# A change to a kernel

A Trainium2 kernel in Tile for eight cores. Each change is traced through the code before it is run; then its result is given, and at the end why.

## The inputs

From the reference program:

~~~python
D_MODEL = 1024
BATCH = 1
SEQ = 2048
DEPTH = 1
CHUNK = 64
EPS = 1e-6
HEAD_DV = 64
MIX_W = D_MODEL
RET_W = MIX_W // 4
GLA_W = MIX_W // 4
HG_W = MIX_W - RET_W - GLA_W
RET_HEADS = RET_W // HEAD_DV
HG_HEADS = HG_W // HEAD_DV
GLA_HEADS = GLA_W // HEAD_DV
RET_DK = 64
HG_DK = 64
GLA_DK = HEAD_DV // 2
RET_KW = RET_HEADS * RET_DK
HG_FD = HG_HEADS * HG_DK
GLA_KW = GLA_HEADS * GLA_DK
GLA_RANK = 16
GLA_GATE_NORM = 16.0
ROPE_BASE = 10000.0
D_FF = 256 * ((8 * D_MODEL // 3 + 255) // 256)
CONV_W = 3
IN_SIZES = (RET_KW, RET_KW, RET_W, RET_W,
            HG_FD, HG_FD, HG_W, HG_W,
            GLA_KW, GLA_KW, GLA_W, GLA_W, GLA_RANK)
N_IN = sum(IN_SIZES)
kernel_name = "hybrid_ret_hgrn2_gla_convffn_adaln"
_drawn_inputs = setup_float32
def setup_float32(seed: int = 0) -> dict:
    key = jax.random.key(0)
    ks = jax.random.split(key, 15)
    f32 = jnp.float32
    def nrm(k, shape, s):
        return jax.random.normal(k, shape, f32) * s
    return {
        "x": nrm(ks[0], (BATCH, SEQ, D_MODEL), 1.0),
        "c": nrm(ks[1], (BATCH, D_MODEL), 1.0),
        "w_in": nrm(ks[2], (DEPTH, D_MODEL, N_IN), D_MODEL ** -0.5),
        "w_gla_up": nrm(ks[3], (DEPTH, GLA_RANK, GLA_KW), GLA_RANK ** -0.5),
        "b_gla": nrm(ks[4], (DEPTH, GLA_KW), 0.01),
        "lb_logits": nrm(ks[5], (DEPTH, HG_FD), 0.5),
        "head_gain": 1.0 + nrm(ks[6], (DEPTH, MIX_W), 0.02),
        "w_out": nrm(ks[7], (DEPTH, MIX_W, D_MODEL), MIX_W ** -0.5),
        "w_ada": nrm(ks[8], (DEPTH, D_MODEL, 6 * D_MODEL), 0.5 * D_MODEL ** -0.5),
        "b_ada": nrm(ks[9], (DEPTH, 6 * D_MODEL), 0.01),
        "w_up": nrm(ks[10], (DEPTH, D_MODEL, 2 * D_FF), D_MODEL ** -0.5),
        "conv_w": nrm(ks[11], (DEPTH, CONV_W, 2 * D_FF), CONV_W ** -0.5),
        "conv_b": nrm(ks[12], (DEPTH, 2 * D_FF), 0.01),
        "w_down": nrm(ks[13], (DEPTH, D_FF, D_MODEL), D_FF ** -0.5),
        "final_gain": 1.0 + nrm(ks[14], (D_MODEL,), 0.02),
    }
def setup_float32(seed=0):
    import zlib
    import numpy as np
    out = dict(_drawn_inputs(seed))
    spreads = {}
    factors = {'b_gla': 25.135,
     'head_gain': 71.122,
     'b_ada': 4.607,
     'conv_b': 106.994,
     'final_gain': 22.307}
    for name, (base, spread) in spreads.items():
        noise = np.random.default_rng([zlib.crc32(name.encode()), seed]).standard_normal(out[name].shape)
        drawn = base * np.exp(spread * noise) if base else spread * noise
        out[name] = __import__('jax').numpy.asarray(drawn.astype(out[name].dtype))
    for name, factor in factors.items():
        out[name] = (out[name] * factor).astype(out[name].dtype)
    return out
def setup_inputs():
    return {k: jnp.asarray(v).astype(jnp.bfloat16) for k, v in setup_float32(0).items()}
~~~

## The kernel

This version passes the check below. Parts that the changes do not touch are left out, as marked.

~~~python
import numpy as np
import ml_dtypes
import concourse.bass as bass
import concourse.tile as tile
from contextlib import ExitStack
from concourse import mybir
from concourse.libnrt import PhysicalAddress, logical_to_physical_core_id
from concourse.kernels.custom_comms.operand import get_peer_info
BF = mybir.dt.bfloat16
F32 = mybir.dt.float32
U16 = mybir.dt.uint16
ACT = mybir.ActivationFunctionType
ALU = mybir.AluOpType
GROUPS = [list(range(8))]
P = 128
T = 256
KT = 8
DFF = 2816
EPS = 1e-6
LOGF_FLOOR = -28.0 * float(np.log(2.0))
LEVELS = (8, 16, 32, 64, 128)
def input_shard_spec():
    return {"x": (None, ("core_a", "core_b", "hbm"), None)}
def _bf(a):
    return np.ascontiguousarray(a).astype(ml_dtypes.bfloat16)
def _tables():
    i = np.arange(P)
    ident = np.eye(P)
# ... lines 29 to 58 left out
    wt = np.zeros((8, P, 40), np.float32)
# ... lines 60 to 70 left out
def kernel(tc, ins, outs):
    ET = mybir.EngineType
    with tc.manual_schedule(engines={ET.PE, ET.Activation, ET.DVE, ET.Pool, ET.SP}):
        _kernel(tc, ins, outs)
def _kernel(tc, ins, outs):
# ... lines 76 to 87 left out
    SYNC = mybir.DependencyInfo(mybir.DependencyClass.Sync, mybir.DependencyReason.DATA)
    with ExitStack() as es:
        cp = es.enter_context(tc.sbuf_pool(name="cp", bufs=1))
# ... lines 91 to 97 left out
        def st(shape, dt, name, tag=None):
            return cur[0].tile(shape, dt, name=name, tag=tag or name)
        def ct(shape, dt, name):
            return cp.tile(shape, dt, name=name)
        def mm(name="mmb"):
            return ps[0].tile([P, 512], F32, name=name, tag="mm")
        def acc(name="accb"):
            return ps[0].tile([P, 512], F32, name=name, tag="acc")
        def quad(name="quad"):
            return ps[0].tile([P, 4, 512], F32, name=name, tag="quad", bufs=1)
        V = nc.vector
        A = nc.scalar
        G = nc.gpsimd
        PE = nc.tensor
        S = nc.sync
        def matmul(o, l, r, start=True, stop=True, **kw):
            return PE.matmul(o, lhsT=l, rhs=r, start=start, stop=stop, **kw)
        def wchunk(name):
            return wp.tile([P, KT, 512], BF, name=name, tag="w")
        def flat(ap):
            return ap.rearrange("p a t -> p (a t)")
        def open_collective(dst):
            ces = ExitStack()
            cc = ces.enter_context(tc.collective(replica_groups=GROUPS, shared_outs=[dst], sems=1))
            return ces, cc
        def send_all(ces, cc, dst, src, pat="R p f -> S p R f"):
            (recv,) = cc.sems
            inc = cc.remote_dma_broadcast_einops(dst, src, remote_sem=recv, repeat=pat)
            cc.wait_inc(recv, inc, acquire=[dst])
            ces.close()
            return cc.last_trigger
# ... lines 129 to 135 left out
        A.dma_start(out=sm[0:8, :], in_=ins["c"][0, :].rearrange("(r p) -> r p", p=P))
        A.dma_start(out=cb[:, 0:128], in_=cbf_d[:, 0:128])
        A.dma_start(out=xt[:, 1, :], in_=xsrc[1])
# ... lines 139 to 141 left out
        G.dma_start(out=sm[8:56, :], in_=ins["b_ada"][0, :].rearrange("(r p) -> r p", p=P))
        G.dma_start(out=sm[56:64, :], in_=ins["head_gain"][0, :].rearrange("(r p) -> r p", p=P))
        G.dma_start(out=sm[64:65, :], in_=ins["b_gla"][0:1, :])
        gup = st([16, P], BF, "gup")
        G.dma_start(out=gup[:], in_=ins["w_gla_up"][0, :, :])
        def load_cols(dst, src, c0, n, eng=S):
            return eng.dma_start(out=dst, in_=src[0, :, c0:c0 + n].rearrange("(k p) c -> p k c", p=P))
        walow = st([P, KT, 16], BF, "walow")
        wc = []
        def load_chunk(parts):
            w = wchunk(f"wc{len(wc)}")
            ds = [load_cols(w[:, :, d0:d0 + n], w_in, c0, n) for (d0, c0, n) in parts]
            wc.append(w)
            return ds[0]
        ident = cb[:, 0:128]
# ... lines 157 to 174 left out
        V.tensor_copy(out=ctx_[:], in_=cpsb[:, 0:8])
        A.activation(out=cex[:], in_=cpsb[:, 0:8], func=ACT.Exp, scale=-1.0)
        V.tensor_scalar(out=cex[:], in0=cex[:], scalar1=1.0, scalar2=None, op0=ALU.add)
        V.reciprocal(out=cex[:], in_=cex[:])
        V.tensor_tensor(out=cact[:], in0=ctx_[:], in1=cex[:], op=ALU.mult)
        def mod_slice(wad, n, name):
            pt = mm()
            for c in range(n):
                for k in range(KT):
                    matmul(pt[:, c:c + 1], wad[:, k, c * P:(c + 1) * P], cact[:, k:k + 1], k == 0, k == KT - 1)
            sl = st([P, n], F32, name)
            V.tensor_copy(out=sl[:], in_=pt[:, 0:n])
            return sl
        def warm(n):
            b = mm("warm")
            for _ in range(n):
                matmul(b[:, 0:P], ident, ident)
        sq_j = st([P, 1024], BF, "sq_j", "sj")
# ... lines 193 to 195 left out
        def rstd(dst, a, b):
            V.tensor_scalar(out=dst, in0=b, scalar1=1.0 / 1024, scalar2=EPS, op0=ALU.mult, op1=ALU.add)
            A.activation(out=dst, in_=a, func=ACT.Ln, scale=1.0 / 1024, bias=dst)
            A.activation(out=dst, in_=dst, func=ACT.Exp, scale=-0.5)
# ... lines 200 to 210 left out
        V.tensor_scalar(out=xn[:, 1, :], in0=xt[:, 1, :], scalar1=rsx[:, 1:2], scalar2=None, op0=ALU.mult)
        rot = st([P, 4, 2, T], BF, "rot", "tc")
        wt = ct([P, 40], F32, "wt")
        masks = st([P, 320], U16, "masks")
        first = load_cols(wc[0][:, :, 256:512], w_in, 1792, 256)
        tc.add_manual_dep(first.ins, trigA.ins.name, SYNC, reason="the exchange goes first")
# ... lines 217 to 223 left out
        load_chunk([(0, 0, 512)])
        S.dma_start(out=wt[:], in_=wt_d[bass.ds(pid, 1), :, :].rearrange("a p c -> p (a c)"))
        S.dma_start(out=masks[:], in_=masks_d[:, :])
        wadB = wchunk("wadB")
# ... lines 228 to 231 left out
        for hf in range(2):
            w = wchunk(f"wo{hf}")
            load_cols(w[:], w_out, hf * 512, 512)
            wo.append(w)
        cvr = ct([88, 2, P], BF, "cvr")
        cwv = ins["conv_w"][0, :, :].rearrange("t (f p) -> t f p", p=P)
        S.dma_start(out=cvr[0:44, 0, :], in_=cwv[0])
        S.dma_start(out=cvr[44:88, 0, :], in_=cwv[1])
        S.dma_start(out=cvr[0:44, 1, :], in_=cwv[2])
        S.dma_start(out=cvr[44:88, 1, :], in_=ins["conv_b"][0, :].rearrange("(f p) -> f p", p=P))
        fg = ct([P, 1024], BF, "fg")
        S.dma_start(out=fg[:], in_=ins["final_gain"][:].partition_broadcast(P))
        A.preload_act_table_set("softplus")
        def warm_q(n):
            b = quad("warmq")
            for _ in range(n):
                matmul(b[:, 0, 0:P], ident, ident)
        smp = quad("smp")
        smpb = smp[:, 0, :].bitcast(BF)
        PE.transpose(smpb[:, 0:65], sm[0:65, :], ident[0:65, 0:65])
        par = ct([P, 65], F32, "par")
        V.tensor_copy(out=par[:], in_=smpb[:, 0:65])
        bada = ct([P, 48], F32, "bada")
        V.tensor_copy(out=bada[:], in_=par[:, 8:56])
        V.tensor_scalar(out=bada[:, 8:16], in0=par[:, 16:24], scalar1=1.0, scalar2=None, op0=ALU.add)
        V.tensor_scalar(out=bada[:, 32:40], in0=par[:, 40:48], scalar1=1.0, scalar2=None, op0=ALU.add)
        hgain = par[:, 56:64]
        nbg = st([P, 1], F32, "nbg")
        V.tensor_scalar(out=nbg[:], in0=par[:, 64:65], scalar1=-1.0, scalar2=None, op0=ALU.mult)
        xpb = [mm()[:].bitcast(BF).rearrange("p (k t) -> p k t", k=2 * 2, t=T) for _ in range(4)]
        for t in range(2):
            for k in range(KT):
                PE.transpose(xpb[k // 2][:, k % 2, t * P:(t + 1) * P], xn[:, t, k * P:(k + 1) * P], ident)
        warm_q(8)
        modA = st([P, 16], F32, "modA")
        V.tensor_tensor(out=modA[:], in0=mallA[:].rearrange("p r c -> p (r c)"), in1=bada[:, 0:16], op=ALU.add)
        hT = st([P, KT, T], BF, "hT", "hT")
        for k in (0, 2, 1, 3, 4, 6, 5, 7):
            if k % 4 < 2:
                V.tensor_scalar(out=hT[:, k, :], in0=xpb[k // 2][:, k % 2, :], scalar1=modA[:, 8 + k:9 + k], scalar2=modA[:, k:k + 1], op0=ALU.mult, op1=ALU.add)
            else:
                A.activation(out=hT[:, k, :], in_=xpb[k // 2][:, k % 2, :], func=ACT.Identity, scale=modA[:, 8 + k:9 + k], bias=modA[:, k:k + 1])
        def projT(bank, half, w, c0, m=P):
            for k in range(KT):
                matmul(bank[0:m, half * T:half * T + T], w[:, k, c0:c0 + m], hT[:, k, :], k == 0, k == KT - 1)
        def proj2(w, c0):
            b = mm()
            projT(b, 0, w, c0)
            projT(b, 1, w, c0 + P)
            return b
        WHF, WA, WHQ, WHI, WV, WR, WG, WHG = wc
        sp = st([P, 5, T], F32, "sp", "ta")
# ... lines 284 to 298 left out
        for i in range(2):
            b = proj2(WHF, i * 256)
            cs = slice(2 * i, 2 * i + 2)
            A.activation(out=flat(sp[:, cs, :]), in_=b[:], func=ACT.Softplus, scale=-1.0)
            A.activation(out=flat(sz[:, cs, :]), in_=b[:], func=ACT.Softplus)
            V.tensor_scalar(out=lf[:, cs, :], in0=sp[:, cs, :], scalar1=-1.0, scalar2=LOGF_FLOOR, op0=ALU.mult, op1=ALU.max)
            for t in range(2 * i, 2 * i + 2):
                V.tensor_tensor_scan(out=cum[:, t, :], data0=onec[:], data1=lf[:, t, :], initial=0.0, op0=ALU.mult, op1=ALU.add)
        b_al = mm()
        projT(b_al, 0, walow, 0, 16)
        al = st([16, T], BF, "al")
        V.tensor_copy(out=al[:], in_=b_al[0:16, 0:T])
        b = proj2(WA, 0)
        V.tensor_copy(out=qt[:, 4, :], in_=b[:, 0:T])
        V.tensor_scalar(out=kt[:, 4, :], in0=b[:, T:2 * T], scalar1=float(32.0 ** -0.5), scalar2=None, op0=ALU.mult)
        b = mm()
        matmul(b[:, 0:T], gup[:], al[:])
        A.activation(out=sp[:, 4, :], in_=b[:, 0:T], func=ACT.Softplus, scale=-1.0, bias=nbg[:])
        A.preload_act_table_set("natural_log_exp_and_others")
        V.tensor_scalar(out=lf[:, 4, :], in0=sp[:, 4, :], scalar1=-1.0 / 16, scalar2=LOGF_FLOOR, op0=ALU.mult, op1=ALU.max)
        V.tensor_tensor_scan(out=cum[:, 4, :], data0=onec[:], data1=lf[:, 4, :], initial=0.0, op0=ALU.mult, op1=ALU.add)
        x2s = cp.tile([P, 5 * T], F32, name="dbase", tag="x2")
        def diff(w, ref, eng, nm, d=None):
            d = dp.tile([P, 5 * T], F32, name="dd" + nm, tag="dd", bufs=3) if d is None else d
            cv = cum[:].rearrange("p a (b w) -> p (a b) w", w=w)
            eng.tensor_tensor(out=d[:].rearrange("p (b w) -> p b w", w=w), in0=cv, in1=cv[:, :, ref:ref + 1].to_broadcast([P, 5 * T // w, w]), op=ALU.subtract)
            return d
        def etile():
            return dp.tile([P, 5 * T], BF, name="ee", tag="ee", bufs=2)
        A.activation(out=flat(kt[:, 0:4, :]), in_=flat(sz[:]), func=ACT.Exp, scale=-1.0)
        d_lv = {}
        d_end = diff(T, T - 1, G, "e")
# ... lines 331 to 333 left out
        def gated_q(i):
            b = proj2(WHQ, i * 256)
            sg = dp.tile([P, 512], F32, name="qsg", tag=f"t{i + 1}", bufs=1)
            A.activation(out=sg[:], in_=b[:], func=ACT.Exp, scale=-1.0)
            A.activation(out=sg[:], in_=sg[:], func=ACT.Ln, bias=onef[:])
            A.activation(out=sg[:], in_=sg[:], func=ACT.Exp, scale=-1.0)
            return b, sg
        def gated_q2(i, b, sg):
            V.tensor_tensor(out=flat(qt[:, 2 * i:2 * i + 2, :]), in0=b[:], in1=sg[:], op=ALU.mult)
        gq0 = gated_q(0)
        gated_q2(0, *gq0)
        e = etile()
        A.activation(out=e[:], in_=d_end[:], func=ACT.Exp, scale=-1.0)
        V.tensor_tensor(out=flat(kd[:, 2:7, :]), in0=kflat, in1=e[:], op=ALU.mult)
        gq1 = gated_q(1)
        e = etile()
        A.activation(out=e[:], in_=d_base[:], func=ACT.Exp, scale=-1.0)
        gated_q2(1, *gq1)
        kb = st([P, 5, T], BF, "kb")
        V.tensor_tensor(out=flat(kb[:]), in0=kflat, in1=e[:], op=ALU.mult)
        e = etile()
        A.activation(out=e[:], in_=d_base[:], func=ACT.Exp)
        qb = st([P, 5, T], BF, "qb", "te")
        V.tensor_tensor(out=flat(qb[:]), in0=qflat, in1=e[:], op=ALU.mult)
        d_lv[128] = diff(256, 127, G, "128")
        vt = st([P, 2, 1024], BF, "vt")
        def values(t):
            b = mm()
            for k in range(KT):
                matmul(b[:], hT[:, k, t * P:(t + 1) * P], WHI[:, k, :], k == 0, k == KT - 1)
            A.copy(out=vt[:, t, 256:768], in_=b[:])
        def values2(t):
            b = mm()
            for k in range(KT):
                matmul(b[:], hT[:, k, t * P:(t + 1) * P], WV[:, k, :], k == 0, k == KT - 1)
            eng = (lambda **kw_: V.tensor_copy(**kw_)) if t else (lambda **kw_: A.copy(**kw_))
            eng(out=vt[:, t, 0:256], in_=b[:, 0:256])
            eng(out=vt[:, t, 768:1024], in_=b[:, 256:512])
        xl = {}
        def level(h):
            d = d_lv[h]
            e = etile()
            x_ = st([P, 5, T], BF, f"xl{h}", {8: "ta", 64: "tb"}.get(h))
            dv = d[:].rearrange("p (b o w) -> p b o w", o=2, w=h)
            ev = e[:].rearrange("p (b o w) -> p b o w", o=2, w=h)
            xv = x_[:].rearrange("p a (b o w) -> p (a b) o w", o=2, w=h)
            for o, sc, src in ((0, -1.0, kflat), (1, 1.0, qflat)):
                A.activation(out=ev[:, :, o, :], in_=dv[:, :, o, :], func=ACT.Exp, scale=sc)
                sv = src.rearrange("p (b o w) -> p b o w", o=2, w=h)
                V.tensor_tensor(out=xv[:, :, o, :], in0=sv[:, :, o, :], in1=ev[:, :, o, :], op=ALU.mult)
            xl[h] = x_
        def halves(hd):
            return slice(64 * hd, 64 * hd + 64)
        mb = masks[:, 0:128]
        mlv = {8: masks[:, 128:192], 16: masks[:, 192:256], 32: masks[:, 256:320]}
        def merge_level(dst, src, h, nh):
            dv = dst.rearrange("p a t (b o w) -> p (a t) b o w", o=2, w=h)[:, :, :, 1, :]
            sv = src.rearrange("p (a b w) -> p a b w", a=nh * 2, w=h)
            if h <= 32:
                m = mlv[h].rearrange("p (b w) -> p b w", w=h).unsqueeze(1).to_broadcast([P, nh * 2, 64 // h, h])
                V.copy_predicated(out=dv, mask=m, data=sv)
            else:
                A.copy(out=dv[0:64, :, 0, :], in_=sv[0:64, :, 0, :])
        def oddcols(x_, pp, a, t, h):
            return x_[pp, a, t * P:(t + 1) * P].rearrange("p (b o w) -> p b o w", o=2, w=h)[:, :, 1, :]
        def ret_scores(hd):
            pp = halves(hd)
            b = mm()
            bv = b[:].rearrange("p (a t c) -> p a t c", a=2, t=2)
            for a in range(2):
                for t in range(2):
                    matmul(bv[:, a, t, :], kd[pp, a, t * P:(t + 1) * P], qi[pp, a, t * P:(t + 1) * P])
            V.tensor_tensor(out=sd[0][:, 2 * hd:2 * hd + 2, :, :].rearrange("p a t c -> p (a t) c"),
                            in0=b[:].rearrange("p (a c) -> p a c", c=P), in1=causal.unsqueeze(1).to_broadcast([P, 4, P]), op=ALU.mult)
            b = mm()
            for a in range(2):
                matmul(b[:, a * P:(a + 1) * P], kd[pp, a, 0:P], qi[pp, a, P:T])
            A.copy(out=flat(sx[0][:, 2 * hd:2 * hd + 2, :]), in_=b[:, 0:256])
        def hg_base():
            q = quad("hgb")
            for hd in range(2):
                pp = halves(hd)
                for ta in range(4):
                    for t in range(2):
                        i = 2 * ta + t
                        matmul(q[:, 2 * hd + i // 4, (i % 4) * P:(i % 4 + 1) * P], kb[pp, ta, t * P:(t + 1) * P], qb[pp, ta, t * P:(t + 1) * P])
            for hd in range(2):
                V.copy_predicated(out=sd[1 + hd][:].rearrange("p a t c -> p (a t) c"),
                                  mask=mb.unsqueeze(1).to_broadcast([P, 8, P]),
                                  data=q[:, 2 * hd:2 * hd + 2, :].rearrange("p n (a c) -> p (n a) c", c=P))
        def hg_level(h):
            for hd in range(2):
                pp = halves(hd)
                b = mm()
                for a in range(4):
                    for t in range(2):
                        matmul(b[:, (2 * a + t) * 64:(2 * a + t + 1) * 64], xl[h][pp, a, t * P:(t + 1) * P], oddcols(xl[h], pp, a, t, h))
                merge_level(sd[1 + hd][:], b[:], h, 4)
        def hg_x():
            for hd in range(2):
                pp = halves(hd)
                b = mm()
                for a in range(4):
                    matmul(b[:, a * P:(a + 1) * P], xl[128][pp, a, 0:P], xl[128][pp, a, P:T])
                A.copy(out=flat(sx[1 + hd][:]), in_=b[:])
        def gla_base():
            q = quad("glb")
            for hd in range(4):
                pp = slice(32 * hd, 32 * hd + 32)
                for t in range(2):
                    matmul(q[:, hd, t * 256:t * 256 + P], kb[pp, 4, t * P:(t + 1) * P], qb[pp, 4, t * P:(t + 1) * P], tile_position=(32 * hd, 0))
                matmul(q[:, hd, 128:256], xl[128][pp, 4, 0:P], xl[128][pp, 4, P:T], tile_position=(32 * hd, 0))
            qv = q[:].rearrange("p a (t c) -> p (a t) c", t=2)
            V.copy_predicated(out=sd[3][:].rearrange("p a t c -> p (a t) c"), mask=mb.unsqueeze(1).to_broadcast([P, 8, P]), data=qv[:, :, 0:P])
            A.copy(out=sx[3][:], in_=q[:, :, 128:256])
        def gla_levels():
            q = quad("gll")
            for hd in range(4):
                pp = slice(32 * hd, 32 * hd + 32)
                for li, h in enumerate((8, 16, 32, 64)):
                    for t in range(2):
                        matmul(q[:, hd, t * 256 + li * 64:t * 256 + li * 64 + 64], xl[h][pp, 4, t * P:(t + 1) * P], oddcols(xl[h], pp, 4, t, h), tile_position=(32 * hd, 0))
            qv = q[:].rearrange("p a (t c) -> p (a t) c", t=2)
            for li, h in enumerate((8, 16, 32, 64)):
                dv = sd[3][:].rearrange("p a t (b o w) -> p (a t) b o w", o=2, w=h)[:, :, :, 1, :]
                sv = qv[:, :, li * 64:li * 64 + 64].rearrange("p a (b w) -> p a b w", w=h)
                if h <= 32:
                    m = mlv[h].rearrange("p (b w) -> p b w", w=h).unsqueeze(1).to_broadcast([P, 8, 64 // h, h])
                    V.copy_predicated(out=dv, mask=m, data=sv)
                else:
                    V.tensor_copy(out=dv[0:64, :, 0, :], in_=sv[0:64, :, 0, :])
        gt = st([P, 8, T], BF, "gt")
        gb = {}
        def gate(w, c0, o):
            gb[o] = proj2(w, c0)
        def gate_silu(o):
            A.activation(out=flat(gt[:, o:o + 2, :]), in_=gb[o][:], func=ACT.Silu)
            G.tensor_tensor(out=gt[:, o:o + 2, :], in0=gt[:, o:o + 2, :], in1=hgain[:, o:o + 2].unsqueeze(2).to_broadcast([P, 2, T]), op=ALU.mult)
        level(8)
        d_lv[16] = diff(32, 15, V, "16")
# ... lines 474 to 482 left out
        def rot_proj(c0):
            b = proj2(WR, c0)
            raw = dp.tile([P, 512], BF, name="raw", tag="raw")
            A.copy(out=raw[:], in_=b[:])
            return b, raw
        def rot_fin(b, raw, ia, dst, eng):
            b2 = mm()
            matmul(b2[:], perm, raw[:])
            t1 = dp.tile([P, 512], F32, name="t1", tag="t1", bufs=1)
            t2 = dp.tile([P, 512], F32, name="t2", tag="t2", bufs=1)
            V.tensor_tensor(out=t1[:], in0=b[:], in1=rot[:, ia, :, :].rearrange("p a t -> p (a t)"), op=ALU.mult)
            V.tensor_tensor(out=t2[:], in0=b2[:], in1=rot[:, ia + 1, :, :].rearrange("p a t -> p (a t)"), op=ALU.mult)
            eng.tensor_tensor(out=flat(dst), in0=t1[:], in1=t2[:], op=ALU.add)
        bk, rawk = rot_proj(256)
        bq, rawq = rot_proj(0)
# ... lines 498 to 502 left out
        kdt = st([P, 2, 7, P], BF, "kdt", "wadA")
        btr = [mm(), mm()]
        btv = [x_[:].bitcast(BF).rearrange("p (a c) -> p a c", c=P) for x_ in btr]
        for t in range(2):
            for a in (2, 3, 4, 5, 6, 0, 1):
                PE.transpose(btv[t][:, a, :], kd[:, a, t * P:(t + 1) * P], ident)
        V.tensor_copy(out=ub[:, 448:453], in_=cum[:, :, T - 1])
        V.tensor_copy(out=ub[:, 458:462], in_=mslB[:])
        V.tensor_tensor(out=ub[:, 453:458], in0=cum[:, :, T - 1], in1=ub[:, 448:453], op=ALU.subtract)
        V.tensor_tensor(out=ub[:, 462:466], in0=mslB[:], in1=ub[:, 458:462], op=ALU.subtract)
        V.memset(ub[:, 466:468], 0.0)
        V.tensor_copy(out=kdt[:, 0, :, :], in_=btv[0][:, 0:7, :])
        A.copy(out=kdt[:, 1, :, :], in_=btv[1][:, 0:7, :])
        level(32)
        e = etile()
        A.activation(out=e[:], in_=flat(cum[:]), func=ACT.Exp)
        u1 = mm()
        u2 = mm()
        for a in range(7):
            for t in range(2):
                if a < 4:
                    o = u1[:, a * P:(a + 1) * P]
                elif a < 6:
                    o = u2[:, (a - 4) * P:(a - 3) * P]
                else:
                    o = u2[:, 256:512]
                n = P if a < 6 else 256
                matmul(o, kdt[:, t, a, :], vt[:, t, a * P:a * P + n], t == 0, t == 1)
        u1v = u1[:].rearrange("p (a c) -> p a c", c=P)
        u2v = u2[:].rearrange("p (a c) -> p a c", c=P)
        ubv = ub[:, 0:448].rearrange("p (a c) -> p a c", c=64)
        for hd in range(2):
            pp = halves(hd)
            V.tensor_copy(out=ubv[pp, 0:4, :], in_=u1v[pp, :, 64 * hd:64 * hd + 64])
            A.copy(out=ubv[pp, 4:6, :], in_=u2v[pp, 0:2, 64 * hd:64 * hd + 64])
        for hd in range(4):
            pp = slice(32 * hd, 32 * hd + 32)
            A.copy(out=ubv[pp, 6, :], in_=u2[pp, 256 + 64 * hd:256 + 64 * hd + 64])
        trigU = send_all(*ccU, uall[:], ub[:])
        V.tensor_tensor(out=flat(qi[:, 2:7, :]), in0=qflat, in1=e[:], op=ALU.mult)
# ... lines 543 to 549 left out
        lg_all = st([P, 8, 5], F32, "lg_all")
        G.tensor_tensor(out=lg_all[:], in0=uall[:, :, 448:453], in1=uall[:, :, 453:458], op=ALU.add)
        lm = st([P, 8, 5], F32, "lm")
        G.tensor_tensor(out=lm[:], in0=lg_all[:], in1=wt[:, 16:24].unsqueeze(2).to_broadcast([P, 8, 5]), op=ALU.mult)
        suf = st([P, 8, 5], F32, "suf")
        G.memset(suf[:, 6:8, :], 0.0)
        for r in range(5, -1, -1):
            G.tensor_tensor(out=suf[:, r, :], in0=suf[:, r + 1, :], in1=lm[:, r + 1, :], op=ALU.add)
        G.tensor_tensor(out=suf[:], in0=suf[:], in1=wt[:, 24:32].unsqueeze(2).to_broadcast([P, 8, 5]), op=ALU.add)
        wr = st([P, 8, 7], F32, "wr")
        G.tensor_copy(out=wr[:, :, 0:2], in_=wt[:, 0:16].rearrange("p (r t) -> p r t", t=2))
        modB = ct([P, 32], F32, "modB")
        G.tensor_tensor(out=modB[:].rearrange("p (r c) -> p r c", c=4), in0=uall[:, :, 458:462], in1=uall[:, :, 462:466], op=ALU.add)
        G.tensor_tensor(out=modB[:], in0=modB[:], in1=bada[:, 16:48], op=ALU.add)
        pu = st([P, 7, 7, 64], BF, "pu", "tc")
        def weigh(eng, r0, r1):
            eng.tensor_tensor(out=pu[:, r0:r1], in0=uall[:, r0:r1, 0:448].rearrange("p r (a c) -> p r a c", c=64),
                              in1=wr[:, r0:r1, :].unsqueeze(3).to_broadcast([P, r1 - r0, 7, 64]), op=ALU.mult)
        def rows_diag(c0, name):
            dg = st([P, KT, P], BF, name + "d", {"g1": "wadA"}.get(name))
            G.tensor_tensor(out=dg[:], in0=ident.unsqueeze(1).to_broadcast([P, KT, P]), in1=modB[:, c0:c0 + KT].unsqueeze(2).to_broadcast([P, KT, P]), op=ALU.mult)
            return dg
        def rows(dg, g):
            for hf in range(2):
                b = mm()
                matmul(b[:], onesm, dg[:, 4 * hf:4 * hf + 4, :].rearrange("p a c -> p (a c)"))
                A.copy(out=g[:, hf * 512:hf * 512 + 512], in_=b[:])
        g1r = st([P, 1024], BF, "g1r", "td")
        g2r = ct([P, 1024], BF, "g2r")
        hg_x()
        A.activation(out=wr[:, :, 2:7], in_=suf[:], func=ACT.Exp)
        A.preload_act_table_set("silu_and_others")
        weigh(G, 0, 3)
        dg1 = rows_diag(0, "g1")
        gate(WG, 0, 0)
        gate_silu(0)
        gla_base()
        weigh(V, 3, 7)
        gate(WG, 256, 6)
        gate_silu(6)
        gla_levels()
        rows(dg1, g1r)
        def scale_wo(eng, hf, k0, k1):
            eng.tensor_tensor(out=wo[hf][:, k0:k1, :], in0=wo[hf][:, k0:k1, :], in1=g1r[:, hf * 512:hf * 512 + 512].unsqueeze(1).to_broadcast([P, k1 - k0, 512]), op=ALU.mult)
        gate(WHG, 0, 2)
        gate_silu(2)
        for hf in range(2):
            scale_wo(V, hf, 0, 2)
        sps = mm()
        for i, r in enumerate((3, 4, 5, 6, 0, 1, 2)):
            matmul(sps[:, 0:448], ident, flat(pu[:, r, :, :]), i == 0, i == 6)
        spv = sps[:, 0:448].rearrange("p (a c) -> p a c", c=64)
        for hd in range(2):
            pp = halves(hd)
            V.tensor_copy(out=sblk[pp, 0:6, 64 * hd:64 * hd + 64], in_=spv[pp, 0:6, :])
        for hd in range(4):
            pp = slice(32 * hd, 32 * hd + 32)
            A.copy(out=sblk[pp, 6 + hd // 2, 64 * (hd % 2):64 * (hd % 2) + 64], in_=spv[pp, 6, :])
        gate(WHG, 256, 4)
        gate_silu(4)
        A.preload_act_table_set("natural_log_exp_and_others")
        scale_wo(G, 0, 4, 8)
        scale_wo(G, 1, 4, 8)
        dg2 = rows_diag(24, "g2")
        hall = ct([P, 8, 16], BF, "hall")
        ccH = open_collective(hall[:])
        cvp = mm()
        cvb = cvp[:].bitcast(BF)
        cv = ct([P, 176], F32, "cv")
        for i in range(2):
            PE.transpose(cvb[:, i * 88:i * 88 + 88], cvr[:, i, :], ident[0:88, 0:88])
        A.copy(out=cv[:], in_=cvb[:, 0:176])
        pes.close()
        ps[0] = es.enter_context(tc.psum_pool(name="ps2", bufs=4, reuse_waits="tile"))
        def s_of(ot, hd):
            if ot < 2:
                g, ix = 0, 2 * hd + ot
            elif ot < 6:
                g, ix = 1 + hd, ot - 2
            else:
                g, ix = 3, 2 * (ot - 6) + hd
            return sd[g][:, ix, 0, :], sd[g][:, ix, 1, :], sx[g][:, ix, :]
        oT = st([P, 8, T], BF, "oT", "tb")
        kw = dict(skip_group_check=True)
        o_, sq_, rs_ = {}, {}, {}
        def av(i):
            o_[i] = o = mm("oq")
            for sub in range(2):
                ot = 2 * i + sub
                for hd in range(2):
                    pp = halves(hd)
                    s0, s1, sxx = s_of(ot, hd)
                    vc = ot * P + hd * 64
                    c0 = sub * T
                    matmul(o[pp, c0:c0 + P], vt[:, 0, vc:vc + 64], s0, sub == 0, False, **kw)
                    matmul(o[pp, c0 + P:c0 + T], vt[:, 1, vc:vc + 64], s1, False, False, **kw)
                    matmul(o[pp, c0 + P:c0 + T], vt[:, 0, vc:vc + 64], sxx, False, False, **kw)
        def inter(i):
            o = o_[i]
            for sub in range(2):
                ot = 2 * i + sub
                matmul(o[:, sub * T:sub * T + T], sblk[:, ot, :], qi[:, min(ot, 6), :], False, True, **kw)
            sq_[i] = dp.tile([P, 512], BF, name="osq", tag="raw")
            A.activation(out=sq_[i][:], in_=o[:], func=ACT.Square)
        def onorm1(i):
            b = acc()
            matmul(b[:], blk64, sq_[i][:])
            rs_[i] = dp.tile([P, 512], F32, name="ors", tag="dd", bufs=3)
            A.activation(out=rs_[i][:], in_=b[:], func=ACT.Ln, bias=eps[:])
            A.activation(out=rs_[i][:], in_=rs_[i][:], func=ACT.Exp, scale=-0.5)
        def onorm2(i):
            on = dp.tile([P, 512], BF, name="on", tag="ee", bufs=2)
            V.tensor_tensor(out=on[:], in0=o_[i][:], in1=rs_[i][:], op=ALU.mult)
            V.tensor_tensor(out=flat(oT[:, 2 * i:2 * i + 2, :]), in0=on[:], in1=flat(gt[:, 2 * i:2 * i + 2, :]), op=ALU.mult)
        yo = {}
        def outproj(t, k0, k1):
            for hf in range(2):
                if k0 == 0:
                    yo[t, hf] = acc()
                    matmul(yo[t, hf][:], ident, xt[:, t, hf * 512:hf * 512 + 512], True, False)
                for k in range(k0, k1):
                    matmul(yo[t, hf][:], oT[:, k, t * P:(t + 1) * P], wo[hf][:, k, :], False, k == KT - 1)
        av(0)
        av(1)
        inter(0)
        inter(1)
        av(2)
        onorm1(0)
        av(3)
        inter(2)
        onorm2(0)
        onorm1(1)
        inter(3)
        outproj(1, 0, 2)
        onorm2(1)
        for hf in range(2):
            scale_wo(V, hf, 2, 4)
        onorm1(2)
        outproj(1, 2, 4)
        onorm2(2)
        onorm1(3)
        onorm2(3)
        outproj(1, 4, 8)
        x2 = cp.tile([P, 2, 2, 1024], BF, name="x2", tag="x2")
        ss2 = ct([P, 4], F32, "ss2")
        rs2 = ct([P, 2], F32, "rs2")
        sq_j = st([P, 1024], BF, "sq_jb", "sj")
        xn2 = st([P, 2, 1024], BF, "xn2", "ta")
        h2 = ct([P, KT, T + 2], BF, "h2")
        hal = ct([P, KT, 2], BF, "hal")
        def norm2_sq(t, hf):
            A.activation(out=sq_j[:, hf * 512:hf * 512 + 512], in_=yo[t, hf][:], func=ACT.Square, accum_out=ss2[:, 2 * t + hf:2 * t + hf + 1])
        def norm2(t):
            rstd(rs2[:, t:t + 1], ss2[:, 2 * t + 1:2 * t + 2], ss2[:, 2 * t:2 * t + 1])
            V.tensor_scalar(out=xn2[:, t, 0:512], in0=yo[t, 0][:], scalar1=rs2[:, t:t + 1], scalar2=None, op0=ALU.mult)
            A.activation(out=xn2[:, t, 512:1024], in_=yo[t, 1][:], func=ACT.Identity, scale=rs2[:, t:t + 1])
        def keep_hi(t):
            for hf in range(2):
                cs = slice(hf * 512, hf * 512 + 512)
                A.copy(out=x2[:, 0, t, cs], in_=yo[t, hf][:])
        def keep_lo(t):
            for hf in range(2):
                cs = slice(hf * 512, hf * 512 + 512)
                V.tensor_tensor(out=x2[:, 1, t, cs], in0=yo[t, hf][:], in1=x2[:, 0, t, cs], op=ALU.subtract)
        def second(t, nd):
            bb = [mm()[:].bitcast(BF).rearrange("p (k c) -> p k c", c=P) for _ in range(2)]
            for k in range(KT):
                g = 0 if k < nd else 1
                PE.transpose(bb[g][:, k, :], xn2[:, t, k * P:(k + 1) * P], ident)
            for k in range(KT):
                dst = h2[:, k, 2 + t * P:2 + (t + 1) * P]
                if k < nd:
                    V.tensor_scalar(out=dst, in0=bb[0][:, k, :], scalar1=modB[:, 16 + k:17 + k], scalar2=modB[:, 8 + k:9 + k], op0=ALU.mult, op1=ALU.add)
                else:
                    A.activation(out=dst, in_=bb[1][:, k, :], func=ACT.Identity, scale=modB[:, 16 + k:17 + k], bias=modB[:, 8 + k:9 + k])
        rows(dg2, g2r)
        norm2_sq(1, 0)
        norm2_sq(1, 1)
        norm2(1)
        outproj(0, 0, 8)
        keep_hi(1)
        second(1, 6)
        V.tensor_copy(out=hal[:], in_=h2[:, :, T:T + 2])
        trigH = send_all(*ccH, hall[:], flat(hal[:]))
        norm2_sq(0, 0)
        norm2_sq(0, 1)
        keep_lo(1)
        norm2(0)
        second(0, 5)
        hm = ct([P, 8, 16], F32, "hm")
        V.tensor_tensor(out=hm[:], in0=hall[:], in1=wt[:, 32:40].unsqueeze(2).to_broadcast([P, 8, 16]), op=ALU.mult)
        hs = ct([P, 16], F32, "hs")
        V.tensor_reduce(out=hs[:], in_=hm[:].rearrange("p r c -> p c r"), op=ALU.add, axis=mybir.AxisListType.X)
        V.tensor_copy(out=h2[:, :, 0:2], in_=hs[:].rearrange("p (k c) -> p k c", c=2))
        keep_hi(0)
        keep_lo(0)
        A.preload_act_table_set("silu_and_others")
        mes.close()
        fp = es.enter_context(tc.sbuf_pool(name="fp", bufs=1, reuse_waits="tile"))
        cur[0] = fp
        dp = es.enter_context(tc.sbuf_pool(name="dp2", bufs=2, reuse_waits="tile"))
        at = st([P, 22, T], BF, "at")
        sq_j = st([P, 1024], BF, "sq_j2")
        wdp = st([P, 22, 1024], BF, "wdn")
        wu = []
        def load_up(c):
            w = wchunk(f"wu{c}")
            ld = load_cols(w[:, :, 0:256], w_up, c * 256, 256)
            if c == 0:
                tc.add_manual_dep(ld.ins, trigU.ins.name, SYNC, reason="the exchange goes first")
            load_cols(w[:, :, 256:512], w_up, DFF + c * 256, 256)
            wu.append(w)
        for c in range(8):
            load_up(c)
        for c in range(11):
            ld = S.dma_start(out=wdp[:, 2 * c:2 * c + 2, :], in_=w_down[0, c * 256:(c + 1) * 256, :].rearrange("(k p) c -> p k c", p=P))
            if c == 0:
                tc.add_manual_dep(ld.ins, trigH.ins.name, SYNC, reason="the exchange goes first")
        for c in range(8, 11):
            load_up(c)
        every = [st([P, 8, 1024], BF, f"every{t}") for t in range(2)]
        TA, TB = 1, 0
        yb = {}
        def y(t, hf):
            return yb[t, hf][:]
        def down(t, hf, f0, f1):
            if f0 == 0:
                yb[t, hf] = acc("yb")
                for part in range(2):
                    matmul(y(t, hf), ident, x2[:, part, t, hf * 512:hf * 512 + 512], part == 0, False)
            for f in range(f0, f1):
                matmul(y(t, hf), at[:, f, t * P:(t + 1) * P], wdp[:, f, hf * 512:hf * 512 + 512], False, f == 21)
        def up(b, w, gate, f, lo, hi):
            c0 = gate * 256 + (f % 2) * P
            for k in range(KT):
                matmul(b[:, lo:hi], w[:, k, c0:c0 + P], h2[:, k, lo:hi], k == 0, k == KT - 1)
        def tap2(b, f):
            a_ = dp.tile([P, T], F32, name="cva", tag="cva", bufs=4)
            A.activation(out=a_[:], in_=b[:, 2:T + 2], func=ACT.Identity, scale=cv[:, 88 + f:89 + f], bias=cv[:, 132 + f:133 + f])
            return a_
        def taps01(b, f, a_):
            V.scalar_tensor_tensor(out=a_[:], in0=b[:, 1:T + 1], scalar=cv[:, 44 + f:45 + f], in1=a_[:], op0=ALU.mult, op1=ALU.add)
            o_ = dp.tile([P, T], BF, name="cvo", tag="cvo", bufs=4)
            V.scalar_tensor_tensor(out=o_[:], in0=b[:, 0:T], scalar=cv[:, f:f + 1], in1=a_[:], op0=ALU.mult, op1=ALU.add)
            return o_
        def glu(f, val, gat):
            sg = dp.tile([P, T], BF, name="sg", tag="sg", bufs=2)
            A.activation(out=sg[:], in_=gat[:], func=ACT.Silu)
            V.tensor_tensor(out=at[:, f, :], in0=sg[:], in1=val[:], op=ALU.mult)
        for c in range(11):
            G.tensor_tensor(out=wdp[:, 2 * c:2 * c + 2, :], in0=wdp[:, 2 * c:2 * c + 2, :], in1=g2r[:].unsqueeze(1).to_broadcast([P, 2, 1024]), op=ALU.mult)
        for t in (1, 0):
            G.memset(every[t][:], 0.0)
        early = {}
        for f in range(2):
            for gate in range(2):
                early[f, gate] = mm()
                up(early[f, gate], wu[f // 2], gate, f, P + 2, T + 2)
        prev = None
        for f in range(22):
            w = wu[f // 2]
            bs = []
            for gate in range(2):
                if f < 2:
                    b = early[f, gate]
                    up(b, w, gate, f, 0, P + 2)
                else:
                    b = mm()
                    up(b, w, gate, f, 0, T + 2)
                bs.append(b)
            av_ = tap2(bs[0], f)
            ag_ = tap2(bs[1], 22 + f)
            val = taps01(bs[0], f, av_)
            gat = taps01(bs[1], 22 + f, ag_)
            if prev is not None:
                glu(*prev)
            prev = (f, val, gat)
            if f >= 2:
                for hf in range(2):
                    down(TA, hf, f - 2, f - 1)
        glu(*prev)
        A.preload_act_table_set("natural_log_exp_and_others")
        down(TB, 0, 0, 12)
        for hf in range(2):
            down(TA, hf, 20, 22)
        ss3 = st([P, 4], F32, "ss3")
        rs3 = st([P, 2], F32, "rs3")
        fin = st([P, 2, 1024], BF, "fin")
        od = out[0, :, :].rearrange("(r t p) d -> t p r d", t=2, p=P)
        pre = st([P, 512], F32, "pre")
        def finish_half(t, hf):
            cs = slice(hf * 512, hf * 512 + 512)
            A.activation(out=sq_j[:, cs], in_=y(t, hf), func=ACT.Square, accum_out=ss3[:, 2 * t + hf:2 * t + hf + 1])
            if hf == 0:
                V.tensor_tensor(out=pre[:], in0=y(t, hf), in1=fg[:, cs], op=ALU.mult)
        def finish_norm(t):
            rstd(rs3[:, t:t + 1], ss3[:, 2 * t + 1:2 * t + 2], ss3[:, 2 * t:2 * t + 1])
            A.activation(out=fin[:, t, 0:512], in_=pre[:], func=ACT.Identity, scale=rs3[:, t:t + 1])
            V.scalar_tensor_tensor(out=fin[:, t, 512:1024], in0=y(t, 1), scalar=rs3[:, t:t + 1], in1=fg[:, 512:1024], op0=ALU.mult, op1=ALU.mult)
        ces = ExitStack()
        cc = ces.enter_context(tc.collective(replica_groups=GROUPS, shared_outs=[every[0][:], every[1][:]], sems=4))
        def to_rank0(t):
            finish_norm(t)
            for arm in tc.SwitchCoreId([mybir.EngineType.Pool]):
                me = arm.logical % 8
                if me == 0:
                    cc.wait_entry_barrier(synchronizes=[every[t][:]])
                    for half, rs in ((0, (1, 2, 3)), (1, (4, 5, 6, 7))):
# ... lines 858 to 861 left out
                        cc.wait_inc(cc.sems[2 * t + half], total, acquire=[every[t][:, rs[0]:rs[-1] + 1, :]])
                else:
                    peer = get_peer_info(arm.pa, _core(arm, arm.logical - me))
                    cc.remote_dma(every[t][:, me, :], fin[:, t, :], remote_sem=cc.sems[2 * t + me // 4], pid=peer.peer_pid, routing_id=peer.peer_routing_id, dma_engine_mask=peer.peer_dma_mask)
# ... lines 866 to 868 left out
        for hf in range(2):
# ... lines 870 to 877 left out
def _core(arm, logical):
    node = arm.node_id_4
    return PhysicalAddress.from_phys(logical_to_physical_core_id(logical, node), node_id=node)
~~~

## The check

Each version is built for the chip and then run in the instruction-level simulator with its race detector on. The run must end, and the outputs must be finite and agree with the reference within bounds. A version can fail by a data race, a semaphore race, a deadlock, NaN or inf, wrong values, a read of memory that it has not written, or a refusal by the build. The simulator fills memory that was never written with NaN and refuses most reads of bytes that still belong to an earlier tile. Tile gives a tile its slot at its first write; tiles of one tag take their slots in the order in which the code first writes them, while other ready work may be reordered; a deadlock over slots is found when the kernel is built.

## Change 1, to the kernel above

~~~diff
--- before.py
+++ after.py
@@ -587,6 +587,7 @@
         weigh(V, 3, 7)
         gate(WG, 256, 6)
         gate_silu(6)
+        dg2 = rows_diag(24, "g2")
         gla_levels()
         rows(dg1, g1r)
         def scale_wo(eng, hf, k0, k1):
@@ -608,9 +609,13 @@
         gate(WHG, 256, 4)
         gate_silu(4)
         A.preload_act_table_set("natural_log_exp_and_others")
-        scale_wo(G, 0, 4, 8)
-        scale_wo(G, 1, 4, 8)
-        dg2 = rows_diag(24, "g2")
+        for hf in range(2):
+            scale_wo(V, hf, 2, 4)
+        for hf in range(2):
+            scale_wo(V, hf, 4, 6)
+        scale_wo(G, 0, 6, 8)
+        scale_wo(G, 1, 6, 8)
+        rows(dg2, g2r)
         hall = ct([P, 8, 16], BF, "hall")
         ccH = open_collective(hall[:])
         cvp = mm()
@@ -665,7 +670,7 @@
         def outproj(t, k0, k1):
             for hf in range(2):
                 if k0 == 0:
-                    yo[t, hf] = acc()
+                    yo[t, hf] = acc() if t else mm("yo0")
                     matmul(yo[t, hf][:], ident, xt[:, t, hf * 512:hf * 512 + 512], True, False)
                 for k in range(k0, k1):
                     matmul(yo[t, hf][:], oT[:, k, t * P:(t + 1) * P], wo[hf][:, k, :], False, k == KT - 1)
@@ -675,75 +680,60 @@
         inter(1)
         av(2)
         onorm1(0)
+        inter(2)
         av(3)
-        inter(2)
-        onorm2(0)
         onorm1(1)
         inter(3)
+        onorm2(0)
         outproj(1, 0, 2)
         onorm2(1)
-        for hf in range(2):
-            scale_wo(V, hf, 2, 4)
         onorm1(2)
+        outproj(0, 0, 2)
+        onorm1(3)
         outproj(1, 2, 4)
         onorm2(2)
-        onorm1(3)
         onorm2(3)
-        outproj(1, 4, 8)
-        x2 = cp.tile([P, 2, 2, 1024], BF, name="x2", tag="x2")
+        outproj(0, 2, 4)
+        outproj(1, 4, 6)
+        outproj(1, 6, 8)
+        x2 = cp.tile([P, 2, 1024], BF, name="x2", tag="x2")
         ss2 = ct([P, 4], F32, "ss2")
         rs2 = ct([P, 2], F32, "rs2")
         sq_j = st([P, 1024], BF, "sq_jb", "sj")
         xn2 = st([P, 2, 1024], BF, "xn2", "ta")
         h2 = ct([P, KT, T + 2], BF, "h2")
         hal = ct([P, KT, 2], BF, "hal")
-        def norm2_sq(t, hf):
-            A.activation(out=sq_j[:, hf * 512:hf * 512 + 512], in_=yo[t, hf][:], func=ACT.Square, accum_out=ss2[:, 2 * t + hf:2 * t + hf + 1])
+        def norm2_sq(t):
+            for hf in range(2):
+                A.activation(out=sq_j[:, hf * 512:hf * 512 + 512], in_=yo[t, hf][:], func=ACT.Square, accum_out=ss2[:, 2 * t + hf:2 * t + hf + 1])
+            for hf in (1, 0):
+                V.tensor_copy(out=x2[:, t, hf * 512:hf * 512 + 512], in_=yo[t, hf][:])
         def norm2(t):
             rstd(rs2[:, t:t + 1], ss2[:, 2 * t + 1:2 * t + 2], ss2[:, 2 * t:2 * t + 1])
-            V.tensor_scalar(out=xn2[:, t, 0:512], in0=yo[t, 0][:], scalar1=rs2[:, t:t + 1], scalar2=None, op0=ALU.mult)
-            A.activation(out=xn2[:, t, 512:1024], in_=yo[t, 1][:], func=ACT.Identity, scale=rs2[:, t:t + 1])
-        def keep_hi(t):
-            for hf in range(2):
-                cs = slice(hf * 512, hf * 512 + 512)
-                A.copy(out=x2[:, 0, t, cs], in_=yo[t, hf][:])
-        def keep_lo(t):
-            for hf in range(2):
-                cs = slice(hf * 512, hf * 512 + 512)
-                V.tensor_tensor(out=x2[:, 1, t, cs], in0=yo[t, hf][:], in1=x2[:, 0, t, cs], op=ALU.subtract)
-        def second(t, nd):
-            bb = [mm()[:].bitcast(BF).rearrange("p (k c) -> p k c", c=P) for _ in range(2)]
+            A.activation(out=xn2[:, t, 640:1024], in_=x2[:, t, 640:1024], func=ACT.Identity, scale=rs2[:, t:t + 1])
+            V.tensor_scalar(out=xn2[:, t, 0:640], in0=x2[:, t, 0:640], scalar1=rs2[:, t:t + 1], scalar2=None, op0=ALU.mult)
+        def second_t(t, nd):
+            bb = [acc()[:].bitcast(BF).rearrange("p (k c) -> p k c", c=P) for _ in range(2)]
             for k in range(KT):
                 g = 0 if k < nd else 1
                 PE.transpose(bb[g][:, k, :], xn2[:, t, k * P:(k + 1) * P], ident)
+            return bb
+        def second_e(t, nd, bb):
             for k in range(KT):
                 dst = h2[:, k, 2 + t * P:2 + (t + 1) * P]
                 if k < nd:
                     V.tensor_scalar(out=dst, in0=bb[0][:, k, :], scalar1=modB[:, 16 + k:17 + k], scalar2=modB[:, 8 + k:9 + k], op0=ALU.mult, op1=ALU.add)
                 else:
                     A.activation(out=dst, in_=bb[1][:, k, :], func=ACT.Identity, scale=modB[:, 16 + k:17 + k], bias=modB[:, 8 + k:9 + k])
-        rows(dg2, g2r)
-        norm2_sq(1, 0)
-        norm2_sq(1, 1)
+        norm2_sq(1)
         norm2(1)
-        outproj(0, 0, 8)
-        keep_hi(1)
-        second(1, 6)
+        outproj(0, 4, 8)
+        norm2_sq(0)
+        bb1 = second_t(1, 5)
+        second_e(1, 5, bb1)
         V.tensor_copy(out=hal[:], in_=h2[:, :, T:T + 2])
         trigH = send_all(*ccH, hall[:], flat(hal[:]))
-        norm2_sq(0, 0)
-        norm2_sq(0, 1)
-        keep_lo(1)
         norm2(0)
-        second(0, 5)
-        hm = ct([P, 8, 16], F32, "hm")
-        V.tensor_tensor(out=hm[:], in0=hall[:], in1=wt[:, 32:40].unsqueeze(2).to_broadcast([P, 8, 16]), op=ALU.mult)
-        hs = ct([P, 16], F32, "hs")
-        V.tensor_reduce(out=hs[:], in_=hm[:].rearrange("p r c -> p c r"), op=ALU.add, axis=mybir.AxisListType.X)
-        V.tensor_copy(out=h2[:, :, 0:2], in_=hs[:].rearrange("p (k c) -> p k c", c=2))
-        keep_hi(0)
-        keep_lo(0)
-        A.preload_act_table_set("silu_and_others")
         mes.close()
         fp = es.enter_context(tc.sbuf_pool(name="fp", bufs=1, reuse_waits="tile"))
         cur[0] = fp
@@ -775,8 +765,7 @@
         def down(t, hf, f0, f1):
             if f0 == 0:
                 yb[t, hf] = acc("yb")
-                for part in range(2):
-                    matmul(y(t, hf), ident, x2[:, part, t, hf * 512:hf * 512 + 512], part == 0, False)
+                matmul(y(t, hf), ident, x2[:, t, hf * 512:hf * 512 + 512], True, False)
             for f in range(f0, f1):
                 matmul(y(t, hf), at[:, f, t * P:(t + 1) * P], wdp[:, f, hf * 512:hf * 512 + 512], False, f == 21)
         def up(b, w, gate, f, lo, hi):
@@ -805,6 +794,19 @@
             for gate in range(2):
                 early[f, gate] = mm()
                 up(early[f, gate], wu[f // 2], gate, f, P + 2, T + 2)
+            if f == 0:
+                bb0 = second_t(0, 5)
+                second_e(0, 5, bb0)
+                A.preload_act_table_set("silu_and_others")
+                hm = ct([P, 8, 16], F32, "hm")
+                V.tensor_tensor(out=hm[:], in0=hall[:], in1=wt[:, 32:40].unsqueeze(2).to_broadcast([P, 8, 16]), op=ALU.mult)
+                hs = ct([P, 16], F32, "hs")
+                V.tensor_reduce(out=hs[:], in_=hm[:].rearrange("p r c -> p c r"), op=ALU.add, axis=mybir.AxisListType.X)
+                V.tensor_copy(out=h2[:, :, 0:2], in_=hs[:].rearrange("p (k c) -> p k c", c=2))
+        for lo, hi in ((2, P + 2), (0, 2)):
+            for f in range(2):
+                for gate in range(2):
+                    up(early[f, gate], wu[f // 2], gate, f, lo, hi)
         prev = None
         for f in range(22):
             w = wu[f // 2]
@@ -812,7 +814,6 @@
             for gate in range(2):
                 if f < 2:
                     b = early[f, gate]
-                    up(b, w, gate, f, 0, P + 2)
                 else:
                     b = mm()
                     up(b, w, gate, f, 0, T + 2)
~~~

### Trace

1. The hunks in order.
 - `dg2 = rows_diag(24, "g2")` moves up, before `gla_levels()`. It touches Pool, `modB` and SBUF tag `g2d`.
 - The `wo` scaling is re-split: V takes k 2..4 and 4..6, and G takes 6..8. `rows(dg2, g2r)` moves before `pes.close()`, so it uses two `mm` banks of the first PSUM pool.
 - `yo[0, hf]` moves from tag `acc` to tag `mm`.
 - The `av`/`inter`/`onorm`/`outproj` calls are reordered. `x2` becomes `[P, 2, 1024]`. `norm2` reads `x2`. `second` is split into `second_t` (tag `acc`) and `second_e`. The t=0 half, the silu preload and the halo sum leave the place before `mes.close()`.
 - `down` adds one residual matmul instead of two.
 - The early loop gets `second_t(0, 5)`, `second_e`, the preload and `hm`/`hs`. The `early` banks are filled in three column ranges, and the `up(b, w, gate, f, 0, P + 2)` in the f loop goes.

2. `dg2` earlier. `modB` is written by two G operations before `weigh(G, 0, 3)`, and `ident` is read only. The tag comes from `{"g1": "wadA"}.get(name)`, which is None for g2, so it has its own tag. No other tile takes its slot.

3. Is every slice of `wo` scaled exactly once? The untouched `scale_wo(V, hf, 0, 2)` covers 0..2, the new lines cover 2..4 and 4..6, and G covers 6..8, each for hf 0 and 1. The later V scaling of 2..4 is deleted, so nothing is scaled twice. `g1r` is written by `rows(dg1, g1r)` earlier. This closes.

4. `rows(dg2, g2r)`: two `mm()` banks, each written by PE and copied out by A before `pes.close()`. `g2r` is a `ct` tile and is written before the G loop over `wdp` reads it.

5. PSUM slots of the second pool, `bufs=4`: mm 4 banks and acc 4 banks, 8 in all. mm order: oq0, oq1, oq2, oq3, yo00, yo01, then four `early`. yo00 and yo01 need oq0 and oq1 back. Their last readers are in `onorm2(0)` and `onorm2(1)`, both coded before `outproj(0, 0, 2)`.
 acc order: b0, b1, yo10, yo11, b2, b3, bb1[0], bb1[1], bb0[0], bb0[1], then `yb`. b2 and b3 need b0 and b1, which are read by the two `Ln` activations already coded. bb1 needs banks of yo10/yo11 or b2/b3, last read by `norm2_sq(1)` or `onorm1`; both come earlier. bb0 needs banks last read earlier, at the latest by `second_e(1, 5, bb1)`. No PE instruction waits on something behind itself.

6. The last `early` banks take yo00 and yo01. Their readers are the Squares and V copies of `norm2_sq(0)`, coded earlier. `norm2(0)` now reads `x2`, not PSUM, so it adds no reader. This closes.

7. SBUF rings. The tag `raw` holds sq_i. sq_2 is written in `inter(2)` after `onorm1(0)` read sq_0, and sq_3 in `inter(3)` after `onorm1(1)` read sq_1. The tag `dd` has `bufs=3`: rs_3 takes rs_0's slot, read by `onorm2(0)`, which precedes `onorm1(3)`. The tag `ee` is written and consumed inside each `onorm2`.

8. Does each `outproj` find its `oT`? `outproj(0, 0, 2)` uses k 0 and 1, from `onorm2(0)`. (2, 4) needs `onorm2(1)`. `outproj(1, 4, 6)` needs `onorm2(2)`, and (6, 8) needs `onorm2(3)`. All precede. For t=0 the pieces are 0..2, 2..4 and 4..8, so k=7 carries the stop. Eight terms for each t.

9. `x2` is now one bf16 copy instead of a high and a low part. `norm2_sq` writes both halves from PSUM, and `norm2` reads 0:640 on V and 640:1024 on A, which covers 1024. The relative rounding is about 2^-9 on a value that ends as a bf16 `fin`. That costs some accuracy, but is of the order of the rounding of the output itself.

10. `second_t(t, 5)`: bank 0 takes k 0..4, evacuated by V; bank 1 takes k 5..7, evacuated by A. No bank has two readers on different engines. `hal` reads columns 256 and 257, which t=1 wrote (130..257).

11. The `early` banks. The first pass writes 130..257, which only needs t=1's `h2`. The second writes 2..129 and the third 0..1. Each `up` starts with k == 0 and stops with k == 7. As the Trainium skill's page on PSUM says, the starting matmul clears the bits of the bank but not its data, so columns 130..257 keep their finished sums. Each bank is read only after all three passes. `h2[:, :, 0:2]` is written by V from `hs` before the (0, 2) pass.

12. Tables. `rstd` for t=0 (Ln, Exp) precedes the moved silu preload on A. After it come Identity and Silu only, until the next preload.

13. Who owns the bytes that `second_t(0, 5)` reads? It transposes `xn2[:, t, k * P:(k + 1) * P]` with t=0. `xn2 = st([P, 2, 1024], BF, "xn2", "ta")`, and `st` allocates from `cur[0]`. That pool is replaced right after `mes.close()` by `cur[0] = fp`, so `xn2` lies in the closed pool's space. Before the change both calls of `second` stood ahead of `mes.close()`. Now the t=0 transposes come after it, after `fp` opens, and after the code has written `wdp` (DMA on S), scaled it on G and written `every` by `G.memset`.

14. Which closed-pool tiles are read late? `h2`, `modB`, `hall`, `wt`, `hm` and `hs` are `ct` tiles of `cp`, and `x2` is in `cp`. Only `xn2` remains. `wdp` alone takes 22 × 1024 × 2 = 45056 bytes and `every` 2 × 16384 per partition, so the new pool overlays a large part of the old region. The exact offsets are not printed.

15. Could the reuse waits save it? `reuse_waits="tile"` makes a new tile wait for the old tile's accessors. If late accessors counted, `wdp` on S would wait for the PE transposes, and those need only `wu[0]`, loaded earlier on S; no cycle would arise. If only accessors up to the closing count, the loads of `wdp` need not wait for these reads, and the transposes find bytes handed to another tile. The code order (write `wdp`, then read `xn2`) supports the second reading: the owner at the point of the read is the `fp` tile.

16. Ranking. Slots, coverage, tables and PSUM close. The precision of `x2` is a small risk. The `xn2` read past `mes.close()` is the one access whose memory the code has given away. The forecast is a refused read of bytes that belong to another tile, with a real chance that the reuse tracking covers the late accessor and the version passes.

Verdict before the run: it reads memory that it has not written, or goes out of bounds (chance of passing: 36 in 100).

### Result

The version passed the check.

## Why change 1 passed

A near version was refused by the build:

~~~text
ValueError: I-1169 (InstTensorCopy): ins[0], tensor 'accb_1104', is in PSUM, which the Pool engine (nc.gpsimd) cannot read or write, and the compiler refuses it. Issue this instruction on nc.vector or nc.scalar, or give it a tensor in SBUF
~~~

From that version to this one:

~~~diff
--- before.py
+++ after.py
@@ -707,11 +707,10 @@
             for hf in range(2):
                 A.activation(out=sq_j[:, hf * 512:hf * 512 + 512], in_=yo[t, hf][:], func=ACT.Square, accum_out=ss2[:, 2 * t + hf:2 * t + hf + 1])
+            for hf in (1, 0):
+                V.tensor_copy(out=x2[:, t, hf * 512:hf * 512 + 512], in_=yo[t, hf][:])
         def norm2(t):
             rstd(rs2[:, t:t + 1], ss2[:, 2 * t + 1:2 * t + 2], ss2[:, 2 * t:2 * t + 1])
-            A.activation(out=xn2[:, t, 0:512], in_=yo[t, 0][:], func=ACT.Identity, scale=rs2[:, t:t + 1])
-            V.tensor_scalar(out=xn2[:, t, 512:1024], in0=yo[t, 1][:], scalar1=rs2[:, t:t + 1], scalar2=None, op0=ALU.mult)
-        def keep(t):
-            for hf in range(2):
-                G.tensor_copy(out=x2[:, t, hf * 512:hf * 512 + 512], in_=yo[t, hf][:])
+            A.activation(out=xn2[:, t, 640:1024], in_=x2[:, t, 640:1024], func=ACT.Identity, scale=rs2[:, t:t + 1])
+            V.tensor_scalar(out=xn2[:, t, 0:640], in0=x2[:, t, 0:640], scalar1=rs2[:, t:t + 1], scalar2=None, op0=ALU.mult)
         def second_t(t, nd):
             bb = [acc()[:].bitcast(BF).rearrange("p (k c) -> p k c", c=P) for _ in range(2)]
@@ -729,5 +728,4 @@
         norm2_sq(1)
         norm2(1)
-        keep(1)
         outproj(0, 4, 8)
         norm2_sq(0)
@@ -737,5 +735,4 @@
         trigH = send_all(*ccH, hall[:], flat(hal[:]))
         norm2(0)
-        keep(0)
         mes.close()
         fp = es.enter_context(tc.sbuf_pool(name="fp", bufs=1, reuse_waits="tile"))
~~~

The rule the near version met is in its message and on the Trainium skill's PSUM page: Pool cannot touch PSUM. There `keep` issued `G.tensor_copy(out=x2[...], in_=yo[t, hf][:])`. The refused input `accb_1104` has the default name from `acc()`, which `yo[1, hf]` uses; the instruction is therefore in `keep(1)`, since `keep` holds the only Pool instructions among the differing lines and the t=0 banks are named `yo0`. This version moves the copy to `V.tensor_copy` in `norm2_sq`; the `wdp` and `wo` scalings left on G use SBUF operands.

The same copy releases the banks sooner: `norm2` reads `x2`, so the `yo[t, hf]` banks are finished after the Squares and copies.

The riskiest moved access is `second_t(0, 5)`, reading `xn2` after `mes.close()`. In Tile a tile's release depends on all its accessors, late ones included, and `fp` has `reuse_waits="tile"`. The transposes are therefore likely ordered before new tiles take those bytes; the offsets are not printed. The order has no cycle: PE's preceding `up` calls use `wu[0]`, whose loads precede the `wdp` loads on S.

The pass settles nothing about the chip.

The trace in hindsight. Step 15 went wrong. It set out both readings of `reuse_waits="tile"`, found no cycle under the first, then preferred the second because "The code order (write `wdp`, then read `xn2`) supports the second reading". Code order supports neither: Tile makes a tile's release depend on every accessor, so a read written after `mes.close()` still holds the bytes. Step 16 makes the same assumption when it calls the bytes memory that "the code has given away"; the order that step 13 lays out is right.

No step tested the new copies' engine against PSUM. `V.tensor_copy(out=x2[...], in_=yo[t, hf][:])` is legal on V and would not be on G, which is the near version's fault. Step 10 checks two-engine reads only for the `second_t` banks, yet A's Square and V's copy both read each `yo` bank. The Trainium skill's PSUM page counts simultaneous reads there as a collision; Tile's serializing of same-bank pairs is what orders them. Step 5 leaves `bb1` between two pairs; if the slots go in rotation, it takes the `yo[1, hf]` banks.

To carry over. When a read is moved past a pool's closing, ask whether the tile's release waits for that late reader and whether that wait can form a cycle, before calling the bytes lost. When a PSUM evacuation changes engine, check that the engine can read PSUM.
